# A change to a kernel

A Trainium2 kernel in raw Bass. Each change is traced through the code before it is run; then its result is given, and at the end why.

## The inputs

From the reference program:

~~~python
D_MODEL = 1024
BATCH = 1
SEQ = 256
DEPTH = 1
N_HEADS = 8
QK_NOPE_DIM = 64
QK_ROPE_DIM = 32
V_HEAD_DIM = 64
Q_LORA_RANK = 256
KV_LORA_RANK = 128
ATTN_WIDTH = N_HEADS * V_HEAD_DIM
CONV_WIDTH = 512
CONV_K = 3
N_BRANCH = 2
BRANCH_WIDTH = 512
D_FF = 2816
N_SUB = 3
ROPE_THETA = 10000.0
Q_BLOCK = 128
EPS = 1e-6
IN_COLS = Q_LORA_RANK + KV_LORA_RANK + QK_ROPE_DIM + 3 * CONV_WIDTH + N_BRANCH * D_MODEL
GRID_W = 64
HEAD_DIM_A = 128
N_Q_HEADS_A = 8
N_KV_HEADS_A = 2
HEAD_DIM_B = 64
N_HEADS_PER_DIL = 4
DIL_PAIRS = ((128, 1), (512, 4), (2048, 16))
N_HEADS_B = N_HEADS_PER_DIL * len(DIL_PAIRS)
BAND_BLOCK = 64
N_REL_BUCKETS = 32
REL_MAX_DIST = 1024
D_FF_2 = 4 * D_MODEL
D_PLE = 256
NORM_EPS = 1e-6
NEG_INF = -1e30
SPLIT_SIZES = (
    N_Q_HEADS_A * HEAD_DIM_A,
    N_KV_HEADS_A * HEAD_DIM_A,
    N_KV_HEADS_A * HEAD_DIM_A,
    N_HEADS_B * HEAD_DIM_B,
    N_HEADS_B * HEAD_DIM_B,
    N_HEADS_B * HEAD_DIM_B,
    D_MODEL,
    D_MODEL,
)
def setup_inputs(seed=0):
    out = dict(first_inputs(seed))
    for name, value in second_inputs(seed + 1).items():
        if name != "x":
            out[name + "_2"] = value
    return out
def setup_inputs(seed=0):
    import zlib
    import numpy as np
    out = dict(_drawn_inputs(seed))
    spreads = {}
    factors = {'b_ada': 2.871,
     'q_a_norm': 8.0,
     'kv_a_norm': 8.0,
     'q_norm_nope': 8.0,
     'k_norm_nope': 8.0,
     'q_norm_rope': 8.0,
     'k_norm_rope': 8.0,
     'norm_mix_g_2': 7.644,
     'b_gate_2': 21.684,
     'q_norm_g_2': 8.0,
     'k_norm_g_2': 8.0,
     'norm_ple_g_2': 200.0,
     'norm_mlp_g_2': 5.835,
     'p_2': 3.428,
     'w_ple_gate_2': 4.888,
     'w_ple_2': 3.437}
    for name, (base, spread) in spreads.items():
        noise = np.random.default_rng([zlib.crc32(name.encode()), seed]).standard_normal(out[name].shape)
        drawn = base * np.exp(spread * noise) if base else spread * noise
        out[name] = __import__('jax').numpy.asarray(drawn.astype(out[name].dtype))
    for name, factor in factors.items():
        out[name] = (out[name] * factor).astype(out[name].dtype)
    return out
~~~

## The kernel

This version passes the check below. Parts that the changes do not touch are left out, as marked.

~~~python
from contextlib import ExitStack
import concourse.bass as bass
from concourse import mybir
F32 = mybir.dt.float32
F32R = mybir.dt.float32r
I32 = mybir.dt.int32
ALU = mybir.AluOpType
ACT = mybir.ActivationFunctionType
AX = mybir.AxisListType
P = 128
S = 256
T = S // P
D = 1024
KD = D // P
N = 512
EPS = 1e-6
UNIT = 4 * N
SLOTS = 3
D_FF = 2816
FG = 256
# ... lines 21 to 24 left out
NOPE, ROPE = 64, 32
QK = NOPE + ROPE
# ... lines 27 to 30 left out
HA, HKV, DA = 8, 2, 128
# ... lines 32 to 41 left out
BIAS_SLOTS = 4
ADA = 3 * 3 * KD
PAIRS = KD
ADA_FIRST = 2 * KD
# ... lines 46 to 52 stand in the diff
U_C0, U_XV, U_GC, U_GB, U_UQ, U_UKV, U_GATE = 33, 35, 37, 39, 41, 42, 43
U_BRC, U_BRA, U_WO = 51, 53, 55
U_KVA, U_QA, U_ZB, U_ZBH, U_GATE2 = 92, 94, 98, 106, 107
U_WOB, U_WOA, U_WO2, U_FF, U_PLE, U_PGATE = 115, 116, 120, 124, 154, 157
UNITS = 161
# ... lines 58 to 72 left out
PI_HI = 6.28125
PI_MID = 0.0019350051879882812
PI_LO = TWO_PI - PI_HI - PI_MID
ROUND = 12582912.0
# ... lines 77 to 83 stand in the diff
        def sb(name, shape, dt=F32):
            return ctx.enter_context(nc.sbuf_tensor(name, shape, dt))
        signals = {}
        def sig(name):
            if name not in signals:
                signals[name] = ctx.enter_context(nc.semaphore(name))
            return signals[name]
        raw = sb("raw", [P, SLOTS, UNIT])
        whi = sb("whi", [P, SLOTS, UNIT], F32R)
        wlo = sb("wlo", [P, SLOTS, UNIT], F32R)
# ... lines 94 to 97 left out
        ident = sb("ident", [P, P])
        ones = sb("ones", [P, P])
# ... lines 100 to 104 left out
        xs = sb("xs", [P, 5, T])
# ... lines 106 to 109 left out
        nm = sb("nm", [P, 16])
        den = sb("den", [P, 16])
        rden = sb("rden", [P, 16])
        qk_gain = sb("qk_gain", [P, 1])
# ... lines 114 to 126 left out
        xn = shaped(sp.take(T * D), "p (t d) -> p t d", t=T)
# ... lines 128 to 135 left out
        gain_row = sp.take(D)
        psig = shaped(sp.take(T * D), "p (t d) -> p t d", t=T)
        trig_at = 19968 - 2 * 2 * T * ROPE
        tables = shaped(arena[:, trig_at:19968], "p (w u t r) -> p w u t r", w=2, u=2, t=T)
        YP = ctx.enter_context(nc.psum_tensor("YP", [P, 4 * N], F32))
        GP = ctx.enter_context(nc.psum_tensor("GP", [P, 2 * N], F32))
        TP = ctx.enter_context(nc.psum_tensor("TP", [P, 2 * N], F32))
        def bank(ps, n):
            return ps[:, n * N:(n + 1) * N]
        def pair(ps, n=0):
            return ps[:, n * N:(n + 2) * N].rearrange("p (t n) -> p t n", t=2)
# ... lines 147 to 156 left out
        by_tile = [(0, 0), (0, 1), (1, 0), (1, 1)]
        by_half = [(0, 0), (1, 0), (0, 1), (1, 1)]
        def part(n):
            return slice(n * N, (n + 1) * N)
        def tok(t):
            return slice(t * P, (t + 1) * P)
        def summed(phase, n):
            return 2 * (phase - 1) + n + 1
# ... lines 165 to 175 left out
        def part_count(phase, i):
            return sum(3 if p % 2 else 1 for p in range(1, phase)) + (i + 1 if phase % 2 else 1)
        dma_raw = [sig(f"unit_loaded{i}") for i in range(SLOTS)]
        w_hi, w_lo, w_used = sig("unit_hi"), sig("unit_lo"), sig("unit_used")
# ... lines 180 to 218 left out
        gb = shaped(sp.take(T * N), "p (t n) -> p t n", t=T)
# ... lines 220 to 224 left out
        c_act = arena[:, c_at:c_at + D]
# ... lines 226 to 235 left out
        gates2 = shaped(sp.take(T * 2 * D), "p (t n) -> p t n", t=T)
# ... lines 237 to 279 left out
        def _(sync):
            def load(v, slot):
                sync.dma_start(raw[:, slot, :], A["stream"][v]).then_inc(dma_raw[slot], 16)
# ... lines 283 to 287 left out
            for t in range(T):
                sync.dma_start(x[:, t, :], A["x"][t * P:(t + 1) * P, :]).then_inc(sig(f"x_loaded{t}"), 16)
# ... lines 290 to 293 left out
            for v in range(SLOTS, SLOTS * OUTER):
                sync.wait_ge(w_lo, v - 2)
# ... lines 296 to 298 left out
            sync.dma_start(tab_ext[0:BUCKETS, :], A["rel_bias"]).then_inc(sig("bias_in"), 16)
            sync.dma_start(onehot[:, :], A["onehot"]).then_inc(sig("bias_in"), 16)
            sync.dma_start(pos_i.bitcast(I32), A["positions"]).then_inc(sig("bias_in"), 16)
            sync.dma_start(rows[:, :], A["rows"].partition_broadcast(P)).then_inc(sig("bias_in"), 16)
            loops = (UNITS - SLOTS * OUTER) // SLOTS
            with sync.Fori(OUTER, OUTER + loops) as q:
                for slot in range(SLOTS):
                    v = q * SLOTS + slot
                    sync.wait_ge(w_lo, v - 2)
                    sync.dma_start(raw[:, slot, :], A["stream"][bass.ds(v, 1)].rearrange("a p n -> (a p) n"))\
                        .then_inc(dma_raw[slot], 16)
# ... lines 310 to 316 stand in the diff
            sync.wait_ge(sig("out_stored"), 16 * len(by_tile))
        @block.gpsimd
        def _(pool):
            def load_ada(b, slot):
                if isinstance(b, int):
                    src = A["ada_t"][b]
                else:
                    src = A["ada_t"][bass.ds(b, 1)].rearrange("a p n -> (a p) n")
                pool.dma_start(ada_slots[slot], src).then_inc(dma_ada[slot], 16)
            nc.gpsimd.memset(ones[:, :], 1.0).then_inc(sig("ones_set"), 1)
# ... lines 327 to 347 left out
            pool.wait_ge(sig("x_rs"), T * 4)
# ... lines 349 to 361 left out
        def _(pe):
            def passes(out_ap, xT, k, t, slot, at, width, start, stop):
                tok = slice(t * P, (t + 1) * P)
                hi, lo = whi[:, slot, at:at + width], wlo[:, slot, at:at + width]
                nc.tensor.matmul(out_ap, xT[0][:, k, tok], hi, start=start, stop=False)
                nc.tensor.matmul(out_ap, xT[0][:, k, tok], lo, start=False, stop=False)
                return nc.tensor.matmul(out_ap, xT[1][:, k, tok], hi, start=False, stop=stop)
            def project(u, xT, nk, outs, width=N, each=None):
                for k in range(nk):
                    if k % 4 == 0:
                        pe.wait_ge(w_lo, u + k // 4 + 1)
# ... lines 373 to 425 left out
            def last_rows(units, xT, phase=None, k0=0):
                for v in units:
                    pe.wait_ge(w_lo, v + 1)
                for t, n in by_tile:
# ... lines 430 to 437 left out
                    if (t, n) != by_tile[-1]:
                        last.then_inc(sig("y_part"), 1)
            def project_tiles(u, xT, nk, outs, phase=None, at=None):
                for t in range(T):
                    for k in range(nk):
                        if t == 0 and k % 4 == 0:
                            pe.wait_ge(w_lo, u + k // 4 + 1)
                        if t == T - 1 and k == at:
                            turn_tile(phase, 0)
                        last = passes(outs[t], xT, k, t, (u + k // 4) % SLOTS, k % 4 * N, N, k == 0, k == nk - 1)
                        if t == T - 1 and k % 4 == 3:
                            last.then_inc(w_used, 1)
                    if t == 0:
                        last.then_inc(sig("y_part"), 1)
# ... lines 452 to 456 left out
            def swiglu(f, u0):
                hid_ready, hidT_ready, turned_h = sig("hid"), sig("hidT"), sig("hid_turned")
                past = GROUPS * f
                def up(v, slot, half):
                    pe.wait_ge(w_lo, v + 1)
# ... lines 462 to 483 left out
                        rows_unit(qc * SLOTS + sc, sc, hidT, 0, 2, False, False)
                        turn(i)
                def places(i):
# ... lines 487 to 499 stand in the diff
                            first_turns(0)
                        for t in range(T):
                            last = passes(first_banks[g][:, t, :], (hT_hi, hT_lo), k, t, k % SLOTS, g * N, N,
                                          k == 0, k == KD - 1)
                        if k == KD - 1 and g < FIRST - 1:
# ... lines 505 to 544 left out
            Y01, Y23, G01, T01 = ([bank(YP, 0), bank(YP, 1)], [bank(YP, 2), bank(YP, 3)],
                                  halves(GP), halves(TP))
            x_hl = (hT_hi, hT_lo)
            pe.wait_ge(sig("c_loaded"), 16)
            pe.wait_ge(sig("ones_set"), 1)
# ... lines 550 to 556 stand in the diff
            pe.wait_ge(sig("x_right1"), 1)
            for k in range(KD):
                for t in range(T):
                    last = nc.tensor.transpose(x_bank(0, k)[:, t * P:(t + 1) * P], xn[:, t, k * P:(k + 1) * P],
                                               ident[:, :])
                if k % 2:
                    last.then_inc(sig("turned0"), 1)
            for _ in range(WARM):
# ... lines 565 to 569 left out
            pe.wait_ge(sig("x_part0"), summed(1, 1))
            bias_row(1, bank(YP, 1))
            pe.wait_ge(sig("x_part1"), summed(1, 0))
# ... lines 573 to 589 left out
            pe.wait_ge(w_lo, U_UQ + 1)
            s = U_UQ % SLOTS
            for t in range(T):
                for k in range(2):
                    passes(bank(YP, 2 + t), cT, k, t, s, k * N, N, k == 0, k == 1)
                for k in range(2):
                    passes(TP[:, t * 256:(t + 1) * 256], cT, k, t, s, 2 * N + k * 256, 256, k == 0, k == 1)
                last = passes(bank(GP, t), cT, 2, t, s, 3 * N, N, True, True)
# ... lines 598 to 604 stand in the diff
            last.then_inc(w_used, 1)
            pe.wait_ge(sig("q_in"), 2)
            project(U_GATE, x_hl, KD, Y23)
            pe.wait_ge(sig("q_in"), 3)
            for k in range(4):
                for t in range(T):
                    last = nc.tensor.transpose(TP[:, k * S + t * P:k * S + (t + 1) * P],
                                               xv[:, t, k * P:(k + 1) * P], ident[:, :])
            last.then_inc(sig("u_turned"), 1)
            pe.wait_ge(sig("k_in"), 2)
            for half in range(2):
                pe.wait_ge(w_lo, U_GATE + 3 + half)
# ... lines 617 to 628 left out
            def some_chunks(a, b, waits):
                for m in range(a, b):
# ... lines 631 to 638 left out
                    if k % 4 == 0:
                        pe.wait_ge(w_lo, u + 1)
# ... lines 641 to 948 left out
            for k in range(KD):
                if k % 4 == 0:
                    pe.wait_ge(w_lo, U_WO2 + k // 4 + 1)
# ... lines 952 to 960 left out
            def ff_up(c, units, halves_=(0, 1)):
                for half, (v, slot) in enumerate(units):
                    if half not in halves_:
                        continue
                    pe.wait_ge(w_lo, v + 1)
# ... lines 966 to 993 left out
            pe.wait_ge(w_lo, U_PLE + 1)
            for t, n in by_half:
                if n:
                    pe.wait_ge(sig("ple_copied"), t + 1)
                for k in range(2):
                    last = passes(bank(GP, t), pT, k, t, U_PLE % SLOTS, (2 * k + n) * N, N, k == 0, k == 1)
                if (t, n) == by_half[-1]:
                    last.then_inc(w_used, 1)
                else:
                    last.then_inc(sig("ple"), 1)
            pe.wait_ge(hidT_ready, past + GROUPS_2)
# ... lines 1005 to 1011 stand in the diff
                v = q * SLOTS + slot
                if not isinstance(v, int) or v >= SLOTS:
                    act.wait_ge(w_used, v - 2)
                act.wait_ge(dma_raw[slot], q * 16 + 16)
                nc.scalar.activation(whi[:, slot, :], raw[:, slot, :], ACT.Copy).then_inc(w_hi, 1)
            def his(a, b):
                for v in range(a, b):
                    hi(v // SLOTS, v % SLOTS)
            def square(phase, t, n):
                act.wait_ge(sig(f"x_part{t}"), summed(phase, n))
                nc.scalar.activation(xn[:, t, part(n)], x[:, t, part(n)], ACT.Square, scale=1.0 / 32,
                                     accum_out=xs[:, 2 * n, t:t + 1]).then_inc(sig(f"squares{t}"), 1)
            def left(phase, t):
                act.wait_ge(sig("x_rs"), T * phase + t + 1)
# ... lines 1026 to 1042 left out
            def gained(phase, t, gain, ks=range(KD)):
                for k in ks:
                    act.wait_ge(sig(f"turned{t}"), turned(phase, t, k))
                    nc.scalar.activation(hT_hi[:, k, tok(t)], x_bank(phase, k)[:, tok(t)], ACT.Identity,
                                         scale=col(gain, k)).then_inc(sig(f"h_hi{t}"), 1)
# ... lines 1048 to 1058 left out
            def spread_gate(sub):
                act.wait_ge(sig("gate_stored"), 16 * (sub + 1))
                act.dma_start(gate_b[:, :], gate_dram[sub:sub + 1].partition_broadcast(P)).then_inc(sig("gate_row"), 16)
            def copy(dst, src, name):
                nc.scalar.activation(dst, src, ACT.Copy).then_inc(sig(name), 1)
# ... lines 1064 to 1072 left out
            def first_h(k):
                act.wait_ge(sig("modA"), k + 1)
                act.wait_ge(ada_done, 2 * k + 2)
                nc.scalar.activation(hy0[:, k, :], xT[:, k, :], ACT.Identity, bias=mod[:, k:k + 1],
                                     scale=modA[:, k:k + 1]).then_inc(sig("hy_ready0"), 1)
                act.wait_ge(sig("hy_ready0"), k + 1)
                nc.scalar.activation(hT_hi[:, k, :], hy0[:, k, :], ACT.Copy).then_inc(sig("h_hi0"), 1)
            def swiglu(f, u0):
# ... lines 1081 to 1086 left out
                def hidden_hi(i, k0=0):
                    act.wait_ge(sig("hid_turned"), i + (GROUPS * f + 1))
                    nc.scalar.activation(hidT[0][:, k0:k0 + 2, :], TP[:, 0:2 * S].rearrange("p (k s) -> p k s", k=2),
                                         ACT.Copy).then_inc(sig("hidT_hi"), 1)
                def places(i):
                    return [(i + (u0 + 2 + j) // SLOTS, (u0 + 2 + j) % SLOTS) for j in range(3)]
                def first_silu_of(i):
# ... lines 1094 to 1098 left out
                        act.wait_ge(sig("hid"), i - 1)
                    nc.scalar.activation(first_silu[i], first_banks[i][:, :, 0:FG], ACT.Silu).then_inc(sig("silu"), 1)
                def first_hi(i):
                    act.wait_ge(sig("hid_turned"), i + 1)
# ... lines 1103 to 1112 stand in the diff
                    his(11, 12)
                    first_hi(2)
                    his(12, 13)
                    first_hi(3)
# ... lines 1117 to 1141 left out
                hi(*a)
                silu_of(i, i * 3 + u0)
                hi(*b)
# ... lines 1145 to 1157 stand in the diff
            def copy_xT(j):
                act.wait_ge(sig("turned0"), j + 1)
                copy(xT[:, 2 * j:2 * j + 2, :], bank(YP, j).rearrange("p (k s) -> p k s", k=2), "xT")
            def first_hi_piece(i):
# ... lines 1162 to 1186 stand in the diff
            square(1, 1, 0)
            bias_copy(0, bank(GP, 0))
            left(1, 0)
            shifted(1, 0, range(4))
            square(1, 1, 1)
# ... lines 1192 to 1199 left out
            act.dma_start(causal[:, :], A["causal"]).then_inc(sig("table_loaded"), 16)
# ... lines 1201 to 1206 left out
            copy(xv[:, :, :], pair(YP, 2), "xv_copied")
            act.wait_ge(sig("latents_turned"), 1)
            for k in range(3):
                nc.scalar.activation(cT[0][:, k, :], TP[:, k * S:(k + 1) * S], ACT.Identity,
                                     scale=col("q_a", k) if k < 2 else col("kv_a"))\
# ... lines 1212 to 1218 stand in the diff
                else:
                    act.wait_ge(w_used, U_UQ + 1)
                nc.scalar.activation(Qn[:, t, :, 0:NOPE], bank(YP, 2 + t).rearrange("p (h d) -> p h d", h=H), ACT.Copy)\
                    .then_inc(sig("q_in"), 1)
                nc.scalar.activation(Kn[:, t, :, 0:NOPE], bank(GP, t).rearrange("p (h d) -> p h d", h=H),
                                     ACT.Copy).then_inc(sig("k_in"), 1)
            nc.scalar.activation(Qn[:, :, :, NOPE:QK], TP[:, 0:2 * 256].rearrange("p (t h d) -> p t h d", t=T, h=H),
                                 ACT.Copy).then_inc(sig("q_in"), 1)
# ... lines 1227 to 1229 left out
            nc.scalar.activation(sqq[:, :, :, :], Qn[:, :, :, :], ACT.Square).then_inc(sig("sq_qk"), 1)
            nc.scalar.activation(sqk[:, :, :, :], Kn[:, :, :, 0:NOPE], ACT.Square).then_inc(sig("sq_qk"), 1)
# ... lines 1232 to 1236 left out
            nc.scalar.activation(gates[:, :, 0:N], pair(YP, 2), ACT.Sigmoid).then_inc(sig("gate_set"), 1)
# ... lines 1238 to 1241 left out
            for k in range(4):
                ins = nc.scalar.activation(oc[:, k, :], uT[:, k, 2:2 + S], ACT.Identity, scale=col("conv", 8 + k))
            ins.then_inc(sig("oc"), 1)
            his(48, 49)
            act.wait_ge(sig("gb_turned"), 1)
            copy(c_late, c_act[:, :], "c_act")
            act.wait_ge(w_used, U_GATE + 4)
            nc.scalar.activation(gates[:, :, N:2 * N], pair(GP), ACT.Sigmoid).then_inc(sig("gate_set"), 1)
            his(49, 50)
# ... lines 1251 to 1257 stand in the diff
                src = TP[0:QK, (r % 2) * N:(r % 2) * N + N].rearrange("p (h s) -> p h s", h=2)
                nc.scalar.activation(dst, src, ACT.Identity, scale=1.0 if r % 2 else qk_gain[0:QK, :])\
                    .then_inc(sig("qkT_copied"), 1)
# ... lines 1261 to 1267 left out
            nc.scalar.activation(gates[:, :, 2 * N:3 * N], pair(YP), ACT.Sigmoid).then_inc(sig("gate_set"), 1)
            def exps(h):
                act.wait_ge(sig("m_ready"), h + 1)
                c = 2 * (h % 4)
                nc.scalar.activation(probs[:, h % 2, 0:P], probs[:, h % 2, 0:P], ACT.Exp,
                                     bias=nm[:, c:c + 1], scale=MLA_SCALE,
                                     accum_out=den[:, c:c + 1])
                nc.scalar.activation(probs[:, h % 2, P:384], probs[:, h % 2, P:384], ACT.Exp,
                                     bias=nm[:, c + 1:c + 2], scale=MLA_SCALE,
                                     accum_out=den[:, c + 1:c + 2]).then_inc(sig("p_ready"), 1)
# ... lines 1278 to 1313 left out
            act.dma_start(tabs_a[:, 0:2, :, :], A["axial"]).then_inc(sig("table_loaded"), 16)
# ... lines 1315 to 1325 left out
            gained(3, 0, "mix")
            gained(3, 1, "mix", range(4))
            his(U_KVA + 2, U_KVA + 3)
# ... lines 1329 to 1336 stand in the diff
            act.wait_ge(sig("x_rs"), T * 4)
            scaled_tiles(ACT.Identity, zkv, pair(YP), "z_copied")
            his(u + 2, u + 4)
            act.wait_ge(w_used, U_QA + 2)
            scaled_tiles(ACT.Identity, zq[:, :, 0:N], pair(YP, 2), "z_copied")
            def half_squares(n):
# ... lines 1343 to 1345 left out
                nc.scalar.activation(sq_q, zq[:, :, n * N:(n + 1) * N], ACT.Square).then_inc(sig("sq_a"), 1)
# ... lines 1347 to 1374 left out
            def exps_a(h):
# ... lines 1376 to 1378 left out
                for t in range(T):
                    c = 2 * (h % 4) + t
                    last = nc.scalar.activation(pa[:, h % 2, t * S:(t + 1) * S],
                                                GP[:, (h % 2) * N + t * S:(h % 2) * N + (t + 1) * S], ACT.Exp,
                                                bias=nm[:, c:c + 1], scale=rs[:, t * HA + h:t * HA + h + 1],
                                                accum_out=den[:, c:c + 1])
                last.then_inc(sig("pa_ready"), 1)
            def exps_b(s):
                act.wait_ge(sig("mb_ready"), s + 1)
                c = 8 + s % 4
                nc.scalar.activation(pa[:, s % 2, 0:SEEN], pa[:, s % 2, 0:SEEN], ACT.Exp, bias=nm[:, c:c + 1],
                                     accum_out=den[:, c:c + 1]).then_inc(sig("pb_ready"), 1)
# ... lines 1391 to 1432 left out
            for n in range(4):
                act.wait_ge(sig("gate2_read"), n + 1)
                nc.scalar.activation(gates2[:, :, n * N:(n + 1) * N], gates2[:, :, n * N:(n + 1) * N],
                                     ACT.Sigmoid).then_inc(sig("gate2_set"), 1)
# ... lines 1437 to 1447 left out
            act.dma_start(pT32[:, :, :], A["p_t"].rearrange("(k p) s -> p k s", p=P)).then_inc(sig("last_loaded"), 16)
            act.dma_start(gain_row[:, :], A["final_g"].partition_broadcast(P)).then_inc(sig("last_loaded"), 16)
# ... lines 1450 to 1466 left out
            act.wait_ge(sig("x_rs"), T * 5)
# ... lines 1468 to 1486 left out
            for t, n in by_tile:
                square(5, t, n)
            his(159, UNITS)
# ... lines 1490 to 1504 stand in the diff
            def link(ins):
                steps[0] += 1
                ins.then_inc(sig("dve_step"), 1)
                dve.wait_ge(sig("dve_step"), steps[0])
            def step(ins):
                steps[0] += 1
                ins.then_inc(sig("dve_step"), 1)
            def settle():
                dve.wait_ge(sig("dve_step"), steps[0])
            def lo(q, slot):
                dve.wait_ge(w_hi, q * SLOTS + slot + 1)
                nc.vector.tensor_tensor(wlo[:, slot, :], raw[:, slot, :], whi[:, slot, :].bitcast(F32), ALU.subtract)\
                    .then_inc(w_lo, 1)
            def los(a, b):
                for v in range(a, b):
                    lo(v // SLOTS, v % SLOTS)
            def lo_piece(v, j):
                slot, c = v % SLOTS, slice(j * N, (j + 1) * N)
                dve.wait_ge(w_hi, v + 1)
                if j == 3:
                    settle()
                ins = nc.vector.tensor_tensor(wlo[:, slot, c], raw[:, slot, c], whi[:, slot, c].bitcast(F32),
                                              ALU.subtract)
                if j < 3:
                    step(ins)
                else:
                    ins.then_inc(w_lo, 1)
            def rsqrt(n, at=0):
                v, y, t_ = stv[:, at:at + n], rs[:, at:at + n], st[:, at:at + n]
                link(nc.vector.tensor_scalar(y.bitcast(I32), v.bitcast(I32), -0.5, RSQRT_SEED, ALU.mult, ALU.add))
                for _ in range(3):
# ... lines 1536 to 1551 stand in the diff
                ins.then_inc(sig("x_rs"), 1)
                if phase < 3 or phase == 6:
                    dve.wait_ge(sig("x_rs"), T * phase + t + 1)
            def norm_factors(phase):
                total, v, nv, y, t_ = [xs[:, j, 0:T] for j in range(5)]
                for t in range(T):
                    dve.wait_ge(sig(f"squares{t}"), 1)
# ... lines 1559 to 1561 left out
                for step in range(3):
                    link(nc.vector.tensor_tensor(t_, y, y, ALU.mult))
                    link(nc.vector.tensor_tensor(t_, t_, nv, ALU.mult))
                    ins = nc.vector.scalar_tensor_tensor(y, t_, 1.5, y, ALU.add, ALU.mult)
                    if step < 2:
                        link(ins)
                ins.then_inc(sig("x_rs"), T)
                dve.wait_ge(sig("x_rs"), T * (phase + 1))
# ... lines 1570 to 1605 left out
            def scaled_lo(name, ready, base, ps, dst, n, gain, first=0):
                for k in range(first, n):
                    dve.wait_ge(sig(ready), base + k - k % 2 + 2)
                    src = ps[:, k * S:(k + 1) * S]
                    if gain is None:
                        ins = nc.vector.tensor_tensor(dst[1][:, k, :], src, dst[0][:, k, :].bitcast(F32), ALU.subtract)
                    else:
                        ins = nc.vector.scalar_tensor_tensor(dst[1][:, k, :], src, col(gain, k),
                                                             dst[0][:, k, :].bitcast(F32), ALU.mult, ALU.subtract)
                    ins.then_inc(sig(name), 1)
# ... lines 1616 to 1620 left out
            def residual(phase, t, n, used, bank_of, sub):
# ... lines 1622 to 1626 left out
                elif phase % 2 or i == 2:
                    dve.wait_ge(sig("y_part"), part_count(phase, i))
# ... lines 1629 to 1631 left out
                if sub is not None:
                    link(nc.vector.tensor_tensor(ytmp[:, i % 2, :], y, gate_b[:, part(n)], ALU.mult))
                    y = ytmp[:, i % 2, :]
                nc.vector.tensor_tensor(x[:, t, part(n)], x[:, t, part(n)], y, ALU.add)\
                    .then_inc(sig(f"x_part{t}"), 1)
            silu_c = [c_act]
            def ada_block(slot, q, dst):
                dve.wait_ge(dma_ada[slot], q * 16 + 16)
# ... lines 1640 to 1648 stand in the diff
                                                   mod[:, n:n + 1]).then_inc(ada_done, 1)
            def rope_angles():
                dve.wait_ge(sig("bias_in"), 64)
                link(nc.vector.tensor_copy(pos_f[:, :], pos_i.bitcast(I32)))
# ... lines 1653 to 1678 left out
            def axial_tables():
                dve.wait_ge(sig("table_loaded"), 32)
                cosx, sinx = tabs_a[:, 0], tabs_a[:, 1]
                for w, name in ((1, "ka"), (0, "qa")):
                    g = row(name)
                    for t in range(T):
# ... lines 1685 to 1688 left out
                        ins = nc.vector.tensor_tensor(tabs_a[:, 2 * w, t, :], g[:, :], cosx[:, t, :], ALU.mult)
                    link(ins)
            def swiglu(f, u0):
# ... lines 1692 to 1736 left out
                def first_hidden_lo(i):
                    dve.wait_ge(sig("hidT_hi"), i + 1)
                    hi_, lo_ = first_hidT(i)
                    nc.vector.tensor_tensor(lo_, first_turn(i).rearrange("p (k s) -> p k s", k=2),
                                            hi_.bitcast(F32), ALU.subtract).then_inc(sig("hidT"), 1)
# ... lines 1742 to 1795 left out
            def gtbank(t, n):
                return bank((GP, TP)[n], t)
            nc.vector.memset(tab_ext[BUCKETS:BUCKETS + 1, :], MASKED).then_inc(sig("tab_ext"), 1)
            dve.wait_ge(sig("x_loaded1"), 16)
            nc.vector.tensor_tensor_reduce(junk[:, 1, :], x[:, 1, :], x[:, 1, :], 1.0, 0.0, ALU.mult, ALU.add,
                                           xs[:, 0, 1:2]).then_inc(sig("squares1"), 1)
            norm_factors(0)
# ... lines 1803 to 1809 stand in the diff
                if i < FIRST - 1:
                    dve.wait_ge(sig("first_whi"), i + 1)
                else:
                    dve.wait_ge(w_hi, 1)
                    dve.wait_ge(sig("first_wlo"), FIRST - 1)
                nc.vector.tensor_tensor(wlo[:, 0, c], raw[:, 0, c], whi[:, 0, c].bitcast(F32), ALU.subtract)\
                    .then_inc(sig("first_wlo") if i < FIRST - 1 else w_lo, 1)
            first_lo_piece(0)
            first_lo_piece(1)
# ... lines 1819 to 1828 stand in the diff
            residual(1, 0, 1, U_FFN[0] + 33, ybank, 0)
            residual(1, 1, 0, U_FFN[0] + 33, ybank, 0)
            norm_factor(1, 0)
# ... lines 1832 to 1847 left out
            for j, (a, w) in enumerate(parts):
                for t in range(T):
                    ins = nc.vector.tensor_tensor_reduce(
# ... lines 1851 to 1881 left out
            link(nc.vector.tensor_copy(Kn[:, :, :, NOPE:QK],
# ... lines 1883 to 1885 left out
            nc.vector.tensor_tensor(xv[:, :, :], xv[:, :, :], pair(GP), ALU.mult).then_inc(sig("u_set"), 1)
            los(41, 43)
            ada_some(51, 54)
# ... lines 1889 to 1895 stand in the diff
                step(nc.vector.tensor_reduce(st[:, t * H:(t + 1) * H], sqq[:, t, :, 0:NOPE], AX.X, ALU.add))
                step(nc.vector.tensor_reduce(st[:, 16 + t * H:16 + (t + 1) * H], sqk[:, t, :, :], AX.X, ALU.add))
                step(nc.vector.tensor_reduce(st[:, 32 + t * H:32 + (t + 1) * H], sqq[:, t, :, NOPE:QK], AX.X, ALU.add))
            los(45, 46)
            settle()
            mean(0, 32, NOPE)
# ... lines 1902 to 1916 left out
            nc.vector.tensor_tensor(qr, ropa[:, :, :, :], ropb[:, :, :, :], ALU.add).then_inc(sig("qk_ready"), 1)
            los(47, 48)
            dve.wait_ge(sig("oc"), 1)
            for j in (1, 0):
                for k in range(4):
                    ins = nc.vector.scalar_tensor_tensor(oc[:, k, :], uT[:, k, j:j + S], col("conv", 4 * j + k),
# ... lines 1923 to 1947 left out
            def heads_out(h):
# ... lines 1949 to 1951 left out
                for t in range(T):
                    a = (2 + h % 2) * N + t * 64
                    ins = nc.vector.tensor_scalar(On[:, t, h * 64:(h + 1) * 64], YP[:, a:a + 64],
                                                  rden[:, c + t:c + t + 1], None, ALU.mult)
                ins.then_inc(sig("o_set"), 1)
# ... lines 1957 to 2051 left out
            def rotate(z, heads, w):
                z = z.rearrange("p t (h d) -> p t h d", h=heads)
                other = swapped[:, 0:T * heads * DA].rearrange("p (t h d) -> p t h d", t=T, h=heads)
                for t in range(T):
                    for half in range(4):
                        a, o = 32 * half, 32 * (half ^ 1)
                        tb = tabs_a[:, 2 * w + 1, t, a:a + 32].unsqueeze(1).to_broadcast([P, heads, 32])
                        ins = nc.vector.tensor_tensor(other[:, t, :, a:a + 32], z[:, t, :, o:o + 32], tb, ALU.mult)
# ... lines 2060 to 2063 left out
                nc.vector.tensor_tensor(z, z, other, ALU.add).then_inc(sig("rot_a"), 1)
                rotated[0] += 1
                dve.wait_ge(sig("rot_a"), rotated[0])
            def rotate_q(n):
                dve.wait_ge(sig("sq_a"), n + 1)
                sq = sq_q.rearrange("p t (h d) -> p t h d", h=HA // 2)
                for t in range(T):
                    a = t * HA + n * HA // 2
                    ins = nc.vector.tensor_reduce(st[:, a:a + HA // 2], sq[:, t], AX.X, ALU.add)
# ... lines 2073 to 2092 left out
            los(u + 5, u + 7)
            rotate_q(1)
            los(u + 7, u + 8)
            mean(0, 16, DA)
# ... lines 2097 to 2103 stand in the diff
                    g = gates2[:, t, n * N:(n + 1) * N]
                    ins = nc.vector.scalar_tensor_tensor(g, bank(YP, 2 + t), xs[:, 3, t:t + 1], g, ALU.mult, ALU.add)
                ins.then_inc(sig("gate2_read"), 1)
            def q_factor(h):
# ... lines 2108 to 2115 left out
            def out_a(h):
# ... lines 2117 to 2119 left out
                for t in range(T):
                    a = (h % 2) * N + t * P
                    ins = nc.vector.tensor_scalar(Oa[:, h, t * P:(t + 1) * P], YP[:, a:a + P],
                                                  rden[:, c + t:c + t + 1], None, ALU.mult)
                ins.then_inc(sig("oa_set"), 1)
            def max_b(s):
# ... lines 2126 to 2132 left out
                nc.vector.tensor_tensor_reduce(pa[:, s % 2, 0:SEEN], bank(GP, s % 2), bias_t[:, s % BIAS_SLOTS], 1.0,
                                               MASKED, ALU.add, ALU.max, mx[:, c:c + 1]).then_inc(sig("bias_used"), 1)
# ... lines 2135 to 2183 left out
            for n in range(2):
# ... lines 2185 to 2189 left out
                nc.vector.tensor_tensor(merged2[:, :, n * N:(n + 1) * N], merged2[:, :, n * N:(n + 1) * N],
                                        gated2[:, :, :], ALU.add).then_inc(sig("merged2"), 1)
# ... lines 2192 to 2205 left out
            def square(c):
                dve.wait_ge(sig("relu"), c + 1)
                if not isinstance(c, int) or c >= 1:
                    dve.wait_ge(sig("hid_turned"), c + 2 * GROUPS)
                nc.vector.tensor_tensor(hid[:, :, :], silu[:, :, :], silu[:, :, :], ALU.mult)\
                    .then_inc(sig("hid"), 1)
            def ff_lo(c):
                dve.wait_ge(sig("hidT_hi"), c + (2 * GROUPS + 1))
                nc.vector.tensor_tensor(hidT[1][:, :, :], TP[:, :].rearrange("p (k s) -> p k s", k=4),
                                        hidT[0][:, :, :].bitcast(F32), ALU.subtract).then_inc(sig("hidT"), 1)
# ... lines 2216 to 2241 left out
            for t in range(T):
                norm_factor(5, t)
            los(159, UNITS)
# ... lines 2245 to 2262 stand in the diff
    f32 = np.float32
    causal = np.where(np.arange(P)[None, :] <= np.arange(P)[:, None], 0.0, MASKED).astype(f32)
    causal = np.concatenate([causal, np.zeros((P, P), f32), causal], axis=1)
# ... lines 2266 to 2284 left out
    for b, (g, phase) in enumerate(((0, -1), (0, 0), (0, 1), (1, 0), (2, 0))):
# ... lines 2286 to 2353 left out
def kernel(**inputs):
# ... lines 2355 to 2361 left out
    def half(v):
# ... lines 2363 to 2395 left out
~~~

## The check

Each version is built for the chip and then run in the instruction-level simulator with its race detector on. The run must end, and the outputs must be finite and agree with the reference within bounds. A version can fail by a data race, a semaphore race, a deadlock, NaN or inf, wrong values, a read of memory that it has not written, or a refusal by the build. The simulator fills memory that was never written with NaN and refuses most reads of bytes that still belong to an earlier tile. The race detector takes semaphore waits and drains, with what follows from them, as order. Queue order serves between TensorE's matmuls and transposes, except in the row-tile case below; on another engine it does not order a compute instruction's write after an earlier compute instruction's read, whatever the distance. It also counts as data races, when nothing orders them, two engines on one PSUM bank and 32-partition quadrant, reads included; two matmuls from different row tiles of one tiling mode into one bank and quadrant; and two Pool instructions in which different Q7 cores both read or both write the same 16 partitions, the cores being counted from each operand's start partition. A wait on an engine's compute instruction covers its earlier compute instructions. Most reads of SBUF or PSUM bytes last written under another tensor's name are refused, padding included.

## Change 1, to the kernel above

~~~diff
--- before.py
+++ after.py
@@ -46,7 +46,7 @@
 ADA_RING3 = 6 * KD
 RING4, RING = 4, 3
 FIRST = 4
-WARM_X, WARM = 8, 16
+WARM_X, WARM = 24, 16
 OUTER = 3
 PIECES = (0, 3, 1, 2)
 U_FFN = (0, 59)
@@ -77,7 +77,9 @@
 HALF_PI = 1.5707963267948966
 SIN_MAX = 3.1415925
 RSQRT_SEED = 1597463007.0
-RS_SCALE = -8192.0
+SEED_2 = 1595932665.0
+STEP_1, STEP_2 = 2.38924456, 0.703952253
+RS_SCALE = -1.0 / (0.375 * STEP_2 ** 5)
 def build(nc, A, out):
     ctx = ExitStack()
     with ctx:
@@ -310,7 +312,7 @@
             for v in range(SLOTS * (OUTER + loops), UNITS):
                 sync.wait_ge(w_lo, v - 2)
                 load(v, v % SLOTS)
-            for i, (t, n) in enumerate(by_tile):
+            for i, (t, n) in enumerate(((0, 0), (0, 1), (1, 1))):
                 sync.wait_ge(sig("out_ready"), i + 1)
                 sync.dma_start(out[t * P:(t + 1) * P, n * N:(n + 1) * N], xn[:, t, n * N:(n + 1) * N])\
                     .then_inc(sig("out_stored"), 16)
@@ -487,13 +489,15 @@
                     return [(i + (u0 - 1 + j) // SLOTS, (u0 - 1 + j) % SLOTS) for j in range(3)]
                 def first_up(k):
                     if k:
-                        pe.wait_ge(w_lo, k + 1)
+                        pe.wait_ge(sig("first_wlo"), FIRST - 1 + k)
                     pe.wait_ge(sig("h0"), k + 1)
                     for i, g in enumerate(PIECES if k == 0 else range(FIRST)):
                         if k == 0 and i < FIRST - 1:
                             pe.wait_ge(sig("first_wlo"), i + 1)
                         elif k == 0:
                             pe.wait_ge(w_lo, 1)
+                        elif i == 2:
+                            pe.wait_ge(w_lo, k + 1)
                         if k == 0 and g == 1:
                             pe.wait_ge(sig("xT"), KD // 2)
                         if k == KD - 1 and g == FIRST - 1:
@@ -550,7 +554,7 @@
             for n in range(2):
                 last = nc.tensor.matmul(bank(GP, n), ones[0:1, :], c_row[:, n * N:(n + 1) * N], start=True, stop=True)
             last.then_inc(sig("c_spread"), 1)
-            pe.wait_ge(sig("consts"), 16 * 2)
+            pe.wait_ge(sig("wide_loaded"), 16)
             for _ in range(WARM_X):
                 nc.tensor.transpose(TP[:, 0:P], ident[:, :], ident[:, :])
             pe.wait_ge(sig("x_left0"), 1)
@@ -598,7 +602,7 @@
                 if t == 0:
                     last.then_inc(sig("uq_tile"), 1)
             last.then_inc(w_used, 1)
-            pe.wait_ge(sig("gb_copied"), 1)
+            pe.wait_ge(sig("rows_set"), 1)
             pe.wait_ge(w_lo, U_UKV + 1)
             for t in range(T):
                 last = passes(bank(YP, t), cT, 2, t, U_UKV % SLOTS, 0, N, True, True)
@@ -1005,7 +1009,16 @@
             pe.wait_ge(sig("ple_copied"), 4)
             last_rows([U_PLE + 1, U_PLE + 2], hidT, 5)
             project_first(5, U_PGATE, [bank(YP, 0), bank(YP, 1)], (0, 4))
-            project_tiles(U_PGATE + 2, x_hl, KD, [bank(YP, 2), bank(YP, 3)])
+            for k in range(KD):
+                if k % 4 == 0:
+                    pe.wait_ge(w_lo, U_PGATE + 2 + k // 4 + 1)
+                last = passes(bank(YP, 2), x_hl, k, 0, (U_PGATE + 2 + k // 4) % SLOTS, k % 4 * N, N, k == 0, k == KD - 1)
+            last.then_inc(sig("y_part"), 1)
+            for half in range(2):
+                for k in range(KD):
+                    last = passes(bank((YP, TP)[half], (3, 1)[half])[:, 0:FG], x_hl, k, 1, (U_PGATE + 2 + k // 4) % SLOTS,
+                                  k % 4 * N + half * FG, FG, k == 0, k == KD - 1)
+                last.then_inc(sig("y_part"), 1)
         @block.scalar
         def _(act):
             def hi(q, slot):
@@ -1103,10 +1116,10 @@
                     nc.scalar.activation(first_hidT(i)[0], first_turn(i).rearrange("p (k s) -> p k s", k=2),
                                          ACT.Copy).then_inc(sig("hidT_hi"), 1)
                 if f == 0:
-                    his(9, 10)
                     for i in range(FIRST - 1):
                         first_silu_of(i)
                     first_hi(0)
+                    his(9, 10)
                     first_silu_of(FIRST - 1)
                     first_hi(1)
                     his(10, 11)
@@ -1145,13 +1158,15 @@
                 hidden_hi(i, 2)
                 hi(*c)
             act.dma_start(c_row, A["c"]).then_inc(sig("c_loaded"), 16)
-            act.dma_start(ident[:, :], A["ident"]).then_inc(sig("consts"), 16)
+            act.dma_start(ident[:, :], A["ident"]).then_inc(sig("wide_loaded"), 16)
             act.dma_start(cols[:, :], A["cols"]).then_inc(sig("consts"), 16)
-            act.wait_ge(sig("c_spread"), 1)
-            nc.scalar.activation(c_act[:, :], GP[:, :], ACT.Silu).then_inc(sig("c_act"), 1)
+            act.wait_ge(sig("ones_set"), 1)
+            nc.scalar.activation(nm[:, 0:1], ones[:, 0:1], ACT.Silu)
             act.wait_ge(sig("x_loaded0"), 16)
             nc.scalar.activation(junk[:, 0, :], x[:, 0, :], ACT.Square, accum_out=xs[:, 0, 0:1])\
                 .then_inc(sig("squares0"), 1)
+            act.wait_ge(sig("c_spread"), 1)
+            nc.scalar.activation(c_act[:, :], GP[:, :], ACT.Silu).then_inc(sig("c_act"), 1)
             act.wait_ge(sig("x_rs"), T)
             nc.scalar.activation(xn[:, 0, :], x[:, 0, :], ACT.Identity, scale=xs[:, 3, 0:1])\
                 .then_inc(sig("x_left0"), 1)
@@ -1162,25 +1177,34 @@
                 c = slice(PIECES[i] * N, (PIECES[i] + 1) * N)
                 nc.scalar.activation(whi[:, 0, c], raw[:, 0, c], ACT.Copy)\
                     .then_inc(sig("first_whi") if i < FIRST - 1 else w_hi, 1)
+            def first_hi_half(k, half):
+                slot, c = k % SLOTS, slice(half * 2 * N, (half + 1) * 2 * N)
+                if half == 0:
+                    if k >= SLOTS:
+                        act.wait_ge(w_used, k - 2)
+                    act.wait_ge(dma_raw[slot], 16 * (k // SLOTS) + 16)
+                nc.scalar.activation(whi[:, slot, c], raw[:, slot, c], ACT.Copy)\
+                    .then_inc(w_hi if half else sig("first_whi"), 1)
             act.wait_ge(dma_raw[0], 16)
             first_hi_piece(0)
             copy_xT(0)
             first_hi_piece(1)
-            act.wait_ge(sig("consts"), 16 * 2)
+            act.wait_ge(sig("consts"), 16)
             first_gain(0)
-            copy_xT(1)
             act.wait_ge(sig("xT"), 1)
             first_h(0)
+            first_hi_piece(2)
+            first_hi_piece(3)
+            copy_xT(1)
             copy_xT(2)
             copy_xT(3)
-            first_hi_piece(2)
-            first_hi_piece(3)
-            his(1, 2)
             act.wait_ge(sig("xT"), KD // 2)
             for k in range(1, KD):
+                first_hi_half(k, 0)
                 first_gain(k)
                 first_h(k)
-                his(k + 1, k + 2)
+                first_hi_half(k, 1)
+            his(KD, KD + 1)
             swiglu(0, U_FFN[0])
             square(1, 0, 0)
             square(1, 0, 1)
@@ -1212,7 +1236,7 @@
                     .then_inc(sig("cT_hi"), 1)
             his(40, 44)
             act.wait_ge(w_used, U_GB + 2)
-            copy(gb[:, :, :], pair(YP), "gb_copied")
+            copy(gb[:, :, :], pair(YP), "rows_set")
             for t in range(T):
                 if t == 0:
                     act.wait_ge(sig("uq_tile"), 1)
@@ -1251,7 +1275,7 @@
             for k in range(4):
                 act.wait_ge(sig("oc"), k + 2)
                 copy(ocT[0][:, k, :], oc[:, k, :], "ocT_hi")
-            act.wait_ge(sig("qk_gain"), 1)
+            act.wait_ge(sig("gain_set"), 1)
             def heads_copy(r):
                 act.wait_ge(sig("qk_turned"), r + 1)
                 dst = (QT, KT)[r % 2][0:QK, r - r % 2:r - r % 2 + 2, :]
@@ -1329,8 +1353,8 @@
             gained(3, 1, "mix", range(4, KD))
             for t, n in by_tile:
                 square(3, t, n)
-            act.dma_start(gates2[:, 0, :], A["b_gate"].partition_broadcast(P)).then_inc(sig("b_gate"), 16)
-            act.dma_start(gates2[:, 1, :], A["b_gate"].partition_broadcast(P)).then_inc(sig("b_gate"), 16)
+            act.dma_start(gates2[:, 0, :], A["b_gate"].partition_broadcast(P)).then_inc(sig("wide_loaded"), 16)
+            act.dma_start(gates2[:, 1, :], A["b_gate"].partition_broadcast(P)).then_inc(sig("wide_loaded"), 16)
             u = U_KVA + 3
             his(u, u + 2)
             act.wait_ge(w_used, U_KVA + 2)
@@ -1490,15 +1514,30 @@
             act.wait_ge(sig("x_rs"), T * 6)
             act.wait_ge(w_used, U_PGATE + 2)
             for i, (t, n) in enumerate(by_half):
+                if i == 3:
+                    break
                 if i == 2:
                     act.wait_ge(sig("y_part"), part_count(6, 2))
-                if i == 3:
-                    act.wait_ge(w_used, UNITS)
                 nc.scalar.activation(psig[:, t, n * N:(n + 1) * N], bank(YP, 2 * n + t), ACT.Sigmoid,
                                      scale=xs[:, 3, t:t + 1]).then_inc(sig("pgate"), 1)
-                if i >= 2:
-                    square(6, t, 0)
-                    square(6, t, 1)
+                if i == 2:
+                    square(6, 0, 0)
+                    square(6, 0, 1)
+                    square(6, 1, 0)
+            for half in range(2):
+                a = slice(N + half * FG, N + (half + 1) * FG)
+                act.wait_ge(sig("y_part"), part_count(6, 2) + half + 1)
+                nc.scalar.activation(psig[:, 1, a], bank((YP, TP)[half], (3, 1)[half])[:, 0:FG], ACT.Sigmoid,
+                                     scale=xs[:, 3, 1:2]).then_inc(sig("pgate"), 1)
+                act.wait_ge(sig("x_part1"), summed(6, 1) + half)
+                nc.scalar.activation(xn[:, 1, a], x[:, 1, a], ACT.Square, scale=1.0 / 32,
+                                     accum_out=xs[:, 2 if half else 4, 1:2]).then_inc(sig("squares1"), 1)
+            act.wait_ge(sig("x_rs"), T * 7)
+            act.wait_ge(sig("gain_set"), 2)
+            nc.scalar.activation(xn[:, 1, 0:N], psig[:, 1, 0:N], ACT.Identity, scale=xs[:, 3, 1:2])\
+                .then_inc(sig("rows_set"), 1)
+            act.wait_ge(sig("rows_set"), 2)
+            act.dma_start(out[P:S, 0:N], xn[:, 1, 0:N]).then_inc(sig("out_stored"), 16)
         @block.vector
         def _(dve):
             steps = [0]
@@ -1536,16 +1575,16 @@
                     link(nc.vector.scalar_tensor_tensor(t_, y, -0.5, y, ALU.mult, ALU.mult))
                     link(nc.vector.tensor_tensor(t_, t_, v, ALU.mult))
                     link(nc.vector.scalar_tensor_tensor(y, t_, 1.5, y, ALU.add, ALU.mult))
-            def norm_factor(phase, t):
+            def norm_factor(phase, t, more=0):
                 part0, v, part1, y, t_ = [xs[:, j, t:t + 1] for j in range(5)]
-                dve.wait_ge(sig(f"squares{t}"), 2 * phase + 1)
+                dve.wait_ge(sig(f"squares{t}"), 2 * phase + 1 + more)
                 link(nc.vector.scalar_tensor_tensor(v, part0, EPS, part1, ALU.add, ALU.add))
-                link(nc.vector.tensor_scalar(y.bitcast(I32), v.bitcast(I32), -0.5, RSQRT_SEED, ALU.mult, ALU.add))
-                for step in range(3):
-                    link(nc.vector.scalar_tensor_tensor(t_, y, v, y, ALU.mult, ALU.mult))
-                    ins = nc.vector.scalar_tensor_tensor(y, t_, (-3.0, -12.0, -768.0)[step], y, ALU.add, ALU.mult)
-                    if step < 2:
-                        link(ins)
+                link(nc.vector.tensor_scalar(y.bitcast(I32), v.bitcast(I32), -0.5, SEED_2, ALU.mult, ALU.add))
+                link(nc.vector.scalar_tensor_tensor(t_, y, v, y, ALU.mult, ALU.mult))
+                link(nc.vector.scalar_tensor_tensor(y, t_, -STEP_1, y, ALU.add, ALU.mult))
+                link(nc.vector.scalar_tensor_tensor(t_, y, v, y, ALU.mult, ALU.mult))
+                link(nc.vector.scalar_tensor_tensor(t_, t_, -10.0 / (3.0 * STEP_2 ** 2), t_, ALU.add, ALU.mult))
+                ins = nc.vector.scalar_tensor_tensor(y, t_, 5.0 / STEP_2 ** 4, y, ALU.add, ALU.mult)
                 if phase in (3, 4, 5):
                     link(ins)
                     ins = nc.vector.tensor_scalar(y, y, 1.0 / RS_SCALE, None, ALU.mult)
@@ -1640,9 +1679,9 @@
                 w = ada_slots[slot]
                 nc.vector.tensor_tensor_reduce(w, w, silu_c[0], 1.0, 0.0, ALU.mult, ALU.add, dst)\
                     .then_inc(ada_done, 1)
-            def ada_pair(m):
+            def ada_pair(m, js=(0, 1)):
                 dve.wait_ge(pair_loaded[m % 4], 16 * (m // 4) + 16)
-                for j in range(2):
+                for j in js:
                     w = ada_pairs[:, m % 4, j, :]
                     n = KD * (1 - j) + m
                     nc.vector.tensor_tensor_reduce(w, w, c_act[:, :], 1.0, col("b_ada", n), ALU.mult, ALU.add,
@@ -1803,7 +1842,7 @@
             nc.vector.tensor_scalar(xn[:, 1, :], x[:, 1, :], xs[:, 3, 1:2], None, ALU.mult)\
                 .then_inc(sig("x_right1"), 1)
             dve.wait_ge(sig("c_act"), 1)
-            dve.wait_ge(sig("consts"), 16 * 2)
+            dve.wait_ge(sig("consts"), 16)
             ada_pair(0)
             def first_lo_piece(i):
                 c = slice(PIECES[i] * N, (PIECES[i] + 1) * N)
@@ -1819,10 +1858,24 @@
             first_lo(0)
             first_lo_piece(2)
             first_lo_piece(3)
+            def first_lo_half(k, half):
+                slot, c = k % SLOTS, slice(half * 2 * N, (half + 1) * 2 * N)
+                if half:
+                    dve.wait_ge(w_hi, k + 1)
+                    dve.wait_ge(sig("first_wlo"), FIRST - 1 + k)
+                else:
+                    dve.wait_ge(sig("first_whi"), FIRST - 1 + k)
+                nc.vector.tensor_tensor(wlo[:, slot, c], raw[:, slot, c], whi[:, slot, c].bitcast(F32), ALU.subtract)\
+                    .then_inc(w_lo if half else sig("first_wlo"), 1)
+            ada_pair(1)
             for k in range(1, KD):
-                ada_pair(k)
-                los(k, k + 1)
+                first_lo_half(k, 0)
                 first_lo(k)
+                if k + 1 < KD:
+                    ada_pair(k + 1, (0,))
+                first_lo_half(k, 1)
+                if k + 1 < KD:
+                    ada_pair(k + 1, (1,))
             swiglu(0, U_FFN[0])
             modulate(1, 1)
             residual(1, 0, 0, U_FFN[0] + 33, ybank, 0)
@@ -1889,7 +1942,7 @@
             los(43, 44)
             ada_some(54, 56)
             nc.vector.tensor_tensor(qk_gain[0:NOPE, :], col("gq")[0:NOPE, :], col("gk")[0:NOPE, :], ALU.mult)
-            nc.vector.memset(qk_gain[NOPE:QK, :], 1.0).then_inc(sig("qk_gain"), 1)
+            nc.vector.memset(qk_gain[NOPE:QK, :], 1.0).then_inc(sig("gain_set"), 1)
             los(44, 45)
             dve.wait_ge(sig("sq_qk"), 2)
             for t in range(T):
@@ -2097,7 +2150,7 @@
             rsqrt(16)
             link(nc.vector.tensor_scalar(rs[:, 0:16], rs[:, 0:16], A_SCALE, None, ALU.mult))
             los(u + 8, u + 11)
-            dve.wait_ge(sig("b_gate"), 32)
+            dve.wait_ge(sig("wide_loaded"), 48)
             def gate_in(n):
                 dve.wait_ge(w_used, U_GATE2 + 2 * n + 2)
                 for t in range(T):
@@ -2245,18 +2298,28 @@
             dve.wait_ge(sig("ple_copied"), 4)
             dve.wait_ge(sig("last_loaded"), 32)
             link(nc.vector.tensor_scalar(gain_row[:, :], gain_row[:, :], 1.0 / RS_SCALE, None, ALU.mult))
-            for i, (t, n) in enumerate(by_half):
+            def gated_sum(i, t, a):
                 dve.wait_ge(sig("pgate"), i + 1)
-                a = slice(n * N, (n + 1) * N)
                 link(nc.vector.tensor_tensor(psig[:, t, a], psig[:, t, a], pe_out[:, t, a], ALU.mult))
                 nc.vector.tensor_tensor(x[:, t, a], x[:, t, a], psig[:, t, a], ALU.add)\
                     .then_inc(sig(f"x_part{t}"), 1)
-                if n:
-                    norm_factor(6, t)
-                    for m in range(2):
-                        a = slice(m * N, (m + 1) * N)
-                        nc.vector.scalar_tensor_tensor(xn[:, t, a], x[:, t, a], xs[:, 3, t:t + 1], gain_row[:, a],
-                                                       ALU.mult, ALU.mult).then_inc(sig("out_ready"), 1)
+            def gained_out(t, a):
+                nc.vector.scalar_tensor_tensor(xn[:, t, a], x[:, t, a], xs[:, 3, t:t + 1], gain_row[:, a],
+                                               ALU.mult, ALU.mult).then_inc(sig("out_ready"), 1)
+            for i, (t, n) in enumerate(by_half[:3]):
+                gated_sum(i, t, part(n))
+            norm_factor(6, 0)
+            gained_out(0, part(0))
+            gained_out(0, part(1))
+            dve.wait_ge(sig("x_part1"), summed(6, 0))
+            nc.vector.tensor_tensor(psig[:, 1, part(0)], x[:, 1, part(0)], gain_row[:, part(0)], ALU.mult)\
+                .then_inc(sig("gain_set"), 1)
+            gated_sum(3, 1, slice(N, N + FG))
+            dve.wait_ge(sig("squares1"), 2 * 6 + 1)
+            link(nc.vector.tensor_tensor(xs[:, 0, 1:2], xs[:, 0, 1:2], xs[:, 4, 1:2], ALU.add))
+            gated_sum(4, 1, slice(N + FG, D))
+            norm_factor(6, 1, 1)
+            gained_out(1, part(1))
 def constants():
     import math
     import numpy as np
~~~

### Trace

1. Inventory, in diff order.
 - `WARM_X` 8 to 24 (TP columns 0:128).
 - `SEED_2`, `STEP_1`, `STEP_2` are new; `RS_SCALE` is redefined.
 - Sync stores three output tiles instead of four.
 - PE `first_up` waits on `first_wlo` for the first two groups and on `w_lo` at i == 2.
 - Constants: ident now signals `wide_loaded`, cols signal `consts`; the b_gate DMAs also signal `wide_loaded`.
 - `gb_copied` becomes `rows_set`; `qk_gain` (the signal) becomes `gain_set`.
 - The last gate projection is unrolled: YP bank 2, then YP bank 3 and TP bank 1, 256 columns each.
 - Act: `his(9, 10)` moves after `first_hi(0)`; a one-column Silu into `nm`; `c_act` moves after `squares0`; `first_hi_half`; a new tail with its own store.
 - Vector: new `norm_factor`, `ada_pair(m, js)`, `first_lo_half`, new tail.

2. Start of the program. Is `ones` written before `nc.scalar.activation(nm[:, 0:1], ones[:, 0:1], ACT.Silu)`? `act.wait_ge(sig("ones_set"), 1)` closes it. Moving the Silu of GP behind `squares0` forms no cycle: PE raises `c_spread` after `c_loaded` and `ones_set` only, and `squares0` needs only `ones_set` and `x_loaded0`. `x_left0` still follows `c_act` on act, so PE's work past `x_left0` still comes after the GP read. The transposes read ident, and PE waits for `wide_loaded` 16; only one DMA has signalled by then. The later pair brings it to 48, and the vector engine waits for the full 48, so no partial count can satisfy it. Readers of cols wait for `consts` 16. Other waits on the old names in omitted lines cannot be seen.

3. Halves of units 1 to 7, counts. `first_whi`: pieces 0 to 2 give 3, each first half adds one, so unit k gives 3+k. `w_hi`: piece 3 gives 1, unit k's second half gives k+1. Vector first half waits `FIRST - 1 + k` = 3+k; second half waits `w_hi` k+1. `first_wlo` likewise reaches 3+k, and `w_lo` reaches k+1. PE at k = 1 waits `first_wlo` 4, then at i == 2 `w_lo` 2; groups 0 and 1 are columns 0:1024, exactly the first half. k = 7: 10, then 8. All agree. `his(KD, KD + 1)` does unit 8 and unit 9 follows in swiglu, so no unit is skipped.

4. Can a half overwrite a slot in use? Unit 3, slot 0: half 0 waits `w_used` 1, and half 1 follows on act. The `wlo` writes wait for `first_whi` 6, raised after that wait, so PE's reads of unit 0 are covered. Raw slot reload waits `w_lo`; the second half waits `first_wlo` of its own first half as well as `w_hi`, so both engines' reads of both halves are finished.

5. Cycles in that loop. Vector: piece 3, `ada_pair(1)`, then k = 1: lo half 0, `first_lo(1)`, pair 2 j=0, lo half 1, pair 2 j=1. Act at k = 1: hi half 0, gain, `first_h(1)` (ada_done 4, given by pair 1), hi half 1. At k = 2 `first_h` wants 6, given before vector enters k = 2. At k = 7 it wants 16, given by pair 7 in trip 6. Act half 0 at k = 3 wants PE to finish unit 0, which needs `xT` 4 and `w_lo` 1, both earlier. No cycle. In-place products on `ada_pairs` keep their j order and `ada_done` count.

6. `his(9, 10)` now follows `first_hi(0)`, which waits `hid_turned` 1. Would vector's first hidden product sit behind a lo of unit 9? That would lock. Vector's order inside `swiglu` is in omitted lines; PE's printed `first_turns(0)` is inside k = 7 and needs no unit 9. Nothing printed shows a cycle. This stays a risk.

7. `norm_factor` arithmetic. With s = 0.703952253, the first step gives y1 = -(2.38924456 - v·y²)y = -z/s, z ≈ 1/sqrt(v). With r = v·z²: t = r/s², then t = r(r - 10/3)/s⁴, then y = -(r² - 10r/3 + 5)z/s⁵. The third-order result is 0.375(r² - 10r/3 + 5)z, so the factor is -1/(0.375 s⁵), the new `RS_SCALE`, about -15.4. With r off by about 1e-3, the remaining error is far below fp32 concern. Phases 3 to 5 divide by the same name, as does `gain_row`. Host gains for the other phases are in omitted lines; a literal 8192 there cannot be excluded. Each in-place step before the last is linked, and the last raises `x_rs`.

8. Last projection. Units 159 and 160, slots 0 and 1; waits `w_lo` 160 and 161 in the first loop. `part_count(6, 2)` = 11 + 1 = 12 for bank 2, then 13 and 14 for the halves; act waits 12, 13, 14. The removed `w_used` increments for these units: printed act waits reach only 158 for `his` and 159 for psig. Is TP bank 1 still being read? Its earlier contents feed the residual or the turned x, and PE's third block follows complete products over all of `x_hl`, whose lo parts come after those reads; the exact `x_bank` map is omitted. Act then reads YP bank 3 while PE writes TP bank 1: different banks.

9. Tail counts. pgate 1, 2, 3 match by_half[:3]; 4 and 5 match `gated_sum(3, ...)` and `(4, ...)`. `x_part1`: 11 after (1,0), then 12, 13; act waits `summed(6, 1) + half` = 12, 13. `squares1`: 11 before, 12 from `square(6, 1, 0)`, 13 and 14 from halves; vector waits 13, then 2·6+1+1 = 14. Sums: xs row 0 plus row 4, then row 2: all three pieces are counted. Row 4 is scratch in `norm_factor`, but row 4 column 1 is read by the linked add first, and act's write follows `x_part1` 12, after phase 5's use. Row 3 column 1 is overwritten only after pgate 5, hence after the sigmoids that scale by it.

10. Tail memory. `psig[:, 1, part(0)]` is rewritten after `x_part1` 11, so the add that read it is done. Act waits `x_rs` 14 and `gain_set` 2 before reading it. Its write to xn[:, 1, 0:N] follows its own square write: `x_rs` 14 follows vector's `squares1` waits, which cover it. xn[:, 1, N:D] is written by vector after `squares1` 14. The act store waits `rows_set` 2 (gb gave 1). Sync's (0,0), (0,1), (1,1) match the three `gained_out`; four stores give 64 in `out_stored`. No output tile is missing.

11. Same-engine hazards on act: the Trainium skill warns that an accumulator result is stale to a following op without a semaphore; here xs rows 4 and 2 go only to vector, through `squares1`. Closed.

12. Weighing. Every printed count and order holds. The riskiest new access is the reuse of xs row 4 and the split squares, closed by `dve.wait_ge(sig("squares1"), 2 * 6 + 1)`. Residual risk lies in vector's unseen swiglu order (a deadlock) and unseen users of renamed signals. The forecast is that the version passes.

Verdict before the run: it passes the check (chance of passing: 77 in 100).

### Result

The version passed the check. It also gave the right result on a Trainium2 chip.

## Why change 1 passed

A near version failed with a data race:

~~~text
PsumBankConflict: PSUM bank conflict (core 0): Activation READ(YP) and the earlier PE WRITE(YP) both use PSUM bank 3, partitions 0-31, and nothing orders them: the earlier instruction is PE instruction #4579 and engine Activation is only synchronized with PE instructions through #4560.
Prior Instruction I-4208 :  PE Matmult out=[dt.float32@YP_set+1792:[[2048, 128], [1, 256]]] in=[dt.float32r@whi_set+3328:[[6144, 128], [1, 256]], dt.float32r@hT_set+1664:[[4096, 128], [1, 128]]] start_tensor_calc=False stop_tensor_calc=False tile_size=(128, 128) tile_position=(0, 0) 
[cut]
~~~

From that version to this one:

~~~diff
--- before.py
+++ after.py
@@ -1017,5 +1017,5 @@
             for half in range(2):
                 for k in range(KD):
-                    last = passes(bank(YP, 3)[:, half * FG:(half + 1) * FG], x_hl, k, 1, (U_PGATE + 2 + k // 4) % SLOTS,
+                    last = passes(bank((YP, TP)[half], (3, 1)[half])[:, 0:FG], x_hl, k, 1, (U_PGATE + 2 + k // 4) % SLOTS,
                                   k % 4 * N + half * FG, FG, k == 0, k == KD - 1)
                 last.then_inc(sig("y_part"), 1)
@@ -1528,5 +1528,5 @@
                 a = slice(N + half * FG, N + (half + 1) * FG)
                 act.wait_ge(sig("y_part"), part_count(6, 2) + half + 1)
-                nc.scalar.activation(psig[:, 1, a], bank(YP, 3)[:, half * FG:(half + 1) * FG], ACT.Sigmoid,
+                nc.scalar.activation(psig[:, 1, a], bank((YP, TP)[half], (3, 1)[half])[:, 0:FG], ACT.Sigmoid,
                                      scale=xs[:, 3, 1:2]).then_inc(sig("pgate"), 1)
                 act.wait_ge(sig("x_part1"), summed(6, 1) + half)
~~~

The tightest place is the last gate projection for tile 1. PE signals `y_part` after each 256-column half. Act waits `part_count(6, 2) + half + 1`, which is 13 and then 14. At 13 act reads the first half, while PE may already be writing the second.

`bank((YP, TP)[half], (3, 1)[half])[:, 0:FG]` puts the halves in YP bank 3 and TP bank 1, so that overlap touches two banks.

The near version used `bank(YP, 3)[:, half * FG:(half + 1) * FG]` for both. Its message shows a PE write at `YP_set+1792`, and 1792 = 3·512 + 256 is the second half. It conflicts with an act read of YP bank 3, and act was synchronized with PE only through #4560, before #4579. The act instruction is not printed. It is likely the first half's sigmoid.

The deciding rule is that two engines may not use one PSUM bank and 32-partition quadrant at once, even at disjoint columns. The check text and the Trainium skill's PSUM page both state it. On the chip such an overlap raises `PSUM_COLLISION` and colliding reads mostly return wrong data. The near version on a chip is not run.

The trace in hindsight. Step 8 decided it: "Act then reads YP bank 3 while PE writes TP bank 1: different banks". The recounts hold: 11 + 1 = 12 for `part_count(6, 2)`, then 13 and 14; `squares1` 13 and 14; `x_rs` 14; four stores make 64. The algebra of step 7 gives about -15.4. Step 12 put the main risk in xs row 4, while the near version broke at the bank that step 8 closes. Doubts resting on left-out lines were renamed signals (2), vector's order in `swiglu` (6), host gains (7) and the `x_bank` map (8). The pass shows no deadlock, unordered access or out-of-bounds value from them in this version.

To carry over. When a PSUM result is split so that one engine reads the first part while TensorE still writes the next, check that the parts lie in different banks, since disjoint columns of one bank and quadrant still collide.
